# A change to a kernel

A Trainium2 kernel in Tile. Each change is traced through the code before it is run; then its result is given, and at the end why.

## The inputs

From the reference program:

~~~python
D_MODEL = 1024
BATCH = 1
SEQ = 128
DEPTH = 2
DEC_BATCH = 1
DEC_SEQ = 256
PAST_LEN = 128
GRID_W = 64
N_MIXERS = 2
N_ATTN_LAYERS = (DEPTH + 1) // 2
N_GMLP_LAYERS = DEPTH // 2
N_HEADS = 16
HEAD_DIM = D_MODEL // N_HEADS
NA_ROWS = 8
NA_COLS = 16
Q_BLOCK = 128
CHUNK = 128
GMLP_WIDTH = 2 * D_MODEL
GMLP_GROUPS = 16
GMLP_GROUP_DIM = GMLP_WIDTH // GMLP_GROUPS
FFN_DIM = 2816
CONV_W = 3
EPS = 1e-6
kernel_name = 'hybrid_natten_gmlp_diffusion_step'
_drawn_inputs = setup_inputs
def setup_inputs(seed: int = 0) -> dict:
    key = jax.random.key(seed)
    ks = jax.random.split(key, 24)
    D, E, F, G = D_MODEL, GMLP_WIDTH, FFN_DIM, GMLP_GROUPS
    nrm = jax.random.normal
    return {
        'x_prompt': nrm(ks[0], (BATCH, SEQ, D), jnp.float32),
        'x_sample': nrm(ks[1], (DEC_BATCH, DEC_SEQ, D), jnp.float32),
        'cache_k': nrm(ks[2], (DEC_BATCH, N_ATTN_LAYERS, N_HEADS, PAST_LEN, HEAD_DIM), jnp.float32),
        'cache_v': nrm(ks[3], (DEC_BATCH, N_ATTN_LAYERS, N_HEADS, PAST_LEN, HEAD_DIM), jnp.float32),
        'c': nrm(ks[4], (DEC_BATCH, D), jnp.float32),
        'c_ctx': nrm(ks[5], (D,), jnp.float32),
        'w_ada': nrm(ks[6], (DEPTH, D, 6 * D), jnp.float32) * D ** -0.5,
        'b_ada': nrm(ks[7], (DEPTH, 6 * D), jnp.float32) * 0.01,
        'norm_mix_g': 1.0 + 0.02 * nrm(ks[8], (DEPTH, D), jnp.float32),
        'norm_ffn_g': 1.0 + 0.02 * nrm(ks[9], (DEPTH, D), jnp.float32),
        'norm_final_g': 1.0 + 0.02 * nrm(ks[10], (D,), jnp.float32),
        'w_qkv': nrm(ks[11], (N_ATTN_LAYERS, D, 3 * D), jnp.float32) * D ** -0.5,
        'w_attn_out': nrm(ks[12], (N_ATTN_LAYERS, D, D), jnp.float32) * D ** -0.5,
        'rpb': 0.2 * nrm(ks[13], (N_ATTN_LAYERS, N_HEADS, 2 * NA_ROWS - 1, 2 * NA_COLS - 1), jnp.float32),
        'w_gmlp_in': nrm(ks[14], (N_GMLP_LAYERS, D, 2 * E), jnp.float32) * D ** -0.5,
        'g_gmlp_v': 1.0 + 0.02 * nrm(ks[15], (N_GMLP_LAYERS, E), jnp.float32),
        'w_spatial': nrm(ks[16], (N_GMLP_LAYERS, G, CHUNK, CHUNK), jnp.float32) * CHUNK ** -0.5,
        'b_spatial': 1.0 + 0.01 * nrm(ks[17], (N_GMLP_LAYERS, G, CHUNK), jnp.float32),
        'w_gmlp_out': nrm(ks[18], (N_GMLP_LAYERS, E, D), jnp.float32) * E ** -0.5,
        'w_ffn_up': nrm(ks[19], (DEPTH, D, 2 * F), jnp.float32) * D ** -0.5,
        'w_ffn_conv': nrm(ks[20], (DEPTH, CONV_W, 2 * F), jnp.float32) * CONV_W ** -0.5,
        'b_ffn_conv': 0.01 * nrm(ks[21], (DEPTH, 2 * F), jnp.float32),
        'w_ffn_down': nrm(ks[22], (DEPTH, F, D), jnp.float32) * F ** -0.5,
    }
def setup_inputs(seed=0):
    import zlib
    import numpy as np
    out = dict(_drawn_inputs(seed))
    spreads = {}
    factors = {'norm_mix_g': 3.261,
     'norm_ffn_g': 2.982,
     'norm_final_g': 24.02,
     'rpb': 22.872,
     'g_gmlp_v': 186.898,
     'b_spatial': 200.0,
     'b_ffn_conv': 7.213,
     'cache_k': 8.0,
     'cache_v': 8.0}
    for name, (base, spread) in spreads.items():
        noise = np.random.default_rng([zlib.crc32(name.encode()), seed]).standard_normal(out[name].shape)
        drawn = base * np.exp(spread * noise) if base else spread * noise
        out[name] = __import__('jax').numpy.asarray(drawn.astype(out[name].dtype))
    for name, factor in factors.items():
        out[name] = (out[name] * factor).astype(out[name].dtype)
    return out
~~~

## The kernel

This version passes the check below. Lines that stand in the diff are not repeated here, as marked.

~~~python
from contextlib import ExitStack
import concourse.bass as bass
import concourse.tile as tile
from concourse import mybir
from concourse.masks import make_identity
from concourse._compat import with_exitstack
F32 = mybir.dt.float32
F32R = mybir.dt.float32r
AF = mybir.ActivationFunctionType
ALU = mybir.AluOpType
AX = mybir.AxisListType
P = 128
D = 1024
KD = D // P
NPR = 128
NSA = 256
NT = NPR + NSA
GROUPS = ((0, 0, NPR), (1, NPR, NT))
HD = 64
NPAIR = 8
E2 = 2048
NG = 16
FF = 2816
KF = FF // P
EPS = 1e-6
NEG = -1e30
# ... lines 27 to 55 stand in the diff
    nc.gpsimd.dma_start(prm, prm_in)
    cond_s = cst.tile([P, KD, 32], F32, name="cond_s")
    nc.vector.memset(cond_s, 0.0)
    nc.scalar.activation(cond_s[:, :, 0:2], cond, AF.Silu)
    ident = cst.tile([P, P], F32, name="ident")
    make_identity(nc, ident)
    ones = cst.tile([P, P], F32, name="ones")
    nc.vector.memset(ones, 1.0)
    mhalf = cst.tile([P, 4], F32, name="mhalf")
# ... lines 65 to 88 stand in the diff
        nc.tensor.matmul(out, a[1], b[0], start=False, stop=stop)
    def split(hi, lo, src):
# ... lines 91 to 150 stand in the diff
                             start=True, stop=True)
        return R
# ... lines 153 to 181 stand in the diff
        for c, a, b in GROUPS:
            nc.vector.scalar_tensor_tensor(x[m][:, a:b], ps[:, a:b], mod(l, gate, m, c),
                                           x[m][:, a:b], ALU.mult, ALU.add)
        square(m)
    def wsel(w, k, s):
        return w[0][:, k, s], w[1][:, k, s]
    def attention(pool, wkp):
        mask = pool.tile([P, 64], F32, name="mask")
        nc.gpsimd.memset(mask, 0.0)
        for rr in range(2):
            mk = mask[64 * rr:64 * rr + 64]
            nc.gpsimd.affine_select(out=mk[:, 0:48], in_=mk[:, 0:48], pattern=[[1, 48]],
                                    compare_op=ALU.is_ge, fill=NEG, base=8,
                                    channel_multiplier=-1)
            nc.gpsimd.affine_select(out=mk[:, 16:64], in_=mk[:, 16:64], pattern=[[-1, 48]],
                                    compare_op=ALU.is_ge, fill=NEG, base=7 - 16,
# ... lines 198 to 230 stand in the diff
                                [[1, 64], [31, 6], [1, 64]]))
            bt = wkp.tile([P, 2, 6, 64], F32, name="bt", tag="bt", bufs=2)
# ... lines 233 to 289 stand in the diff
                for i, vv in enumerate((V[:, 1, vs], V[:, 2, vs], cv[:, vs])):
# ... lines 291 to 306 stand in the diff
        nc.scalar.activation(t, ps[:, :NT], AF.Identity, bias=col(O_CB + l * 44 + i), scale=cw[1])
        for _, a, b in GROUPS:
            nc.vector.scalar_tensor_tensor(t[:, a + 1:b], ps[:, a:b - 1], cw[0], t[:, a + 1:b],
                                           ALU.mult, ALU.add)
# ... lines 311 to 357 stand in the diff
        mv = pool.tile([P, 3, 2], F32, name="mv")
        mhi = [pool.tile([P, NT], F32R, name=f"mhi{g}") for g in range(NG)]
# ... lines 360 to 369 stand in the diff
            for b in range(3):
                d = vn[:, b, 512 * q:512 * q + 512]
                nc.scalar.activation(d, acc[b], AF.Gelu_apprx_tanh)
# ... lines 373 to 396 stand in the diff
            for b in range(3):
                nc.tensor.matmul(pm[:, b * P:b * P + P], vn[:, b, g * P:g * P + P],
                                 ws[:, g % 2, :], start=True, stop=True)
            m = wkp.tile([P, 3, P], F32, name="m", tag="m")
            nc.vector.scalar_tensor_tensor(
                m, pm[:, :NT].rearrange("p (b c) -> p b c", c=P), col(O_GV + g),
                bs[:, g % 2, :].unsqueeze(1).to_broadcast([P, 3, P]), ALU.mult, ALU.add)
# ... lines 404 to 439 stand in the diff
    import numpy as np
    A = {n: np.asarray(a) for n, a in inp.items()}
    def feat(a):
        a = a.reshape(a.shape[:-1] + (a.shape[-1] // P, P))
        return np.moveaxis(a, -1, 0)
    xx = np.concatenate([A["x_prompt"][0], A["x_sample"][0]], axis=0)
    xT = xx.T.reshape(KD, P, NT).transpose(1, 0, 2)
    cond = feat(np.stack([A["c_ctx"], A["c"][0]])).transpose(0, 2, 1)
    prm = np.concatenate([
        feat(A["norm_mix_g"]).reshape(P, -1), feat(A["norm_ffn_g"]).reshape(P, -1),
        feat(A["norm_final_g"]), feat(A["g_gmlp_v"][0]),
        feat(A["w_ffn_conv"]).reshape(P, -1), feat(A["b_ffn_conv"]).reshape(P, -1)], axis=1)
# ... lines 452 to 462 stand in the diff
    import numpy as np
    import concourse.bacc as bacc
    from concourse.bass_utils import run_bass_kernel_spmd
    nc = bacc.Bacc("TRN2", target_bir_lowering=False, num_devices=1)
    arrays, args = {}, []
    for name, a in _layout(inputs).items():
        a = np.ascontiguousarray(a)
        arrays[f"in_{name}"] = a
        args.append(nc.dram_tensor(f"in_{name}", a.shape, mybir.dt.from_np(a.dtype),
                                   kind="ExternalInput").ap())
    for name, shape in _OUTS:
        args.append(nc.dram_tensor(f"out_{name}", shape, F32, kind="ExternalOutput").ap())
    with tile.TileContext(nc) as tc:
        backbone(tc, *args)
    r = run_bass_kernel_spmd(nc, [arrays], core_ids=[0]).results[0]
    yT = r["out_yT"].transpose(1, 0, 2).reshape(D, NT)
    y = yT.T
    sk = r["out_skT"].reshape(2, HD, NPAIR, NPR).transpose(2, 0, 3, 1).reshape(1, 1, 16, NPR, HD)
    sv = r["out_sv"].reshape(NPR, 16, HD).transpose(1, 0, 2).reshape(1, 1, 16, NPR, HD)
    return (np.ascontiguousarray(y[:NPR])[None], np.ascontiguousarray(y[NPR:])[None],
            np.ascontiguousarray(sk), np.ascontiguousarray(sv))
~~~

## The check

Each version is built for the chip and then run in the instruction-level simulator with its race detector on. The run must end, and the outputs must be finite and agree with the reference within bounds. A version can fail by a data race, a semaphore race, a deadlock, NaN or inf, wrong values, a read of memory that it has not written, or a refusal by the build. The simulator fills memory that was never written with NaN and refuses most reads of bytes that still belong to an earlier tile. Tile gives a tile its slot at its first write; tiles of one tag take their slots in the order in which the code first writes them, while other ready work may be reordered; a deadlock over slots is found when the kernel is built. The race detector takes semaphore waits and drains, with what follows from them, as order. Queue order serves between TensorE's matmuls and transposes, except in the row-tile case below; on another engine it does not order a compute instruction's write after an earlier compute instruction's read, whatever the distance. It also counts as data races, when nothing orders them, two engines on one PSUM bank and 32-partition quadrant, reads included; two matmuls from different row tiles of one tiling mode into one bank and quadrant; and two Pool instructions in which different Q7 cores both read or both write the same 16 partitions, the cores being counted from each operand's start partition. A wait on an engine's compute instruction covers its earlier compute instructions. Most reads of SBUF or PSUM bytes last written under another tensor's name are refused, padding included.

## Change 1, to the kernel above

~~~diff
--- before.py
+++ after.py
@@ -27,29 +27,32 @@
 SM, CM, GM, SF, CF, GF = range(6)
 O_MIXG, O_FFNG, O_FIN, O_GV, O_CW, O_CB = 0, 16, 32, 40, 56, 320
 NPRM = 408
+ADA_BUFS = 4
 @with_exitstack
 def backbone(ctx: ExitStack, tc: tile.TileContext, xT_in, cond_in, b_ada_in, prm_in,
-             ckT_in, cv_in, wsT_in, bs_in, rpb_in, w_ada, w_qkv, w_o, w_gin, w_gout,
-             w_up, w_down, yT_out, skT_out, sv_out):
+             ckT_in, cv_in, wsT_in, bs_in, rpb_in, w_ada, w_ada0, w_qk, w_v, w_o, w_gu, w_gv,
+             w_gout, w_up, w_down, yT_out, skT_out, sv_out):
     nc = tc.nc
     PSUM = bass.MemoryType.PSUM
     cst = ctx.enter_context(tc.tile_pool(name="cst", bufs=1))
-    stg = ctx.enter_context(tc.tile_pool(name="stg", bufs=3))
-    whp = ctx.enter_context(tc.tile_pool(name="whp", bufs=3))
-    wlp = ctx.enter_context(tc.tile_pool(name="wlp", bufs=3))
+    stg = ctx.enter_context(tc.tile_pool(name="stg", bufs=5))
+    whp = ctx.enter_context(tc.tile_pool(name="whp", bufs=5))
+    wlp = ctx.enter_context(tc.tile_pool(name="wlp", bufs=5))
+    adp = ctx.enter_context(tc.tile_pool(name="adp", bufs=ADA_BUFS))
     hp = ctx.enter_context(tc.tile_pool(name="hp", bufs=1))
-    tmp = ctx.enter_context(tc.tile_pool(name="tmp", bufs=2))
+    tmp = ctx.enter_context(tc.tile_pool(name="tmp", bufs=1))
     ps_mm = ctx.enter_context(tc.tile_pool(name="ps_mm", bufs=3, space=PSUM))
     ps_sc = ctx.enter_context(tc.tile_pool(name="ps_sc", bufs=2, space=PSUM))
-    ps_tp = ctx.enter_context(tc.tile_pool(name="ps_tp", bufs=2, space=PSUM))
+    ps_ta = ctx.enter_context(tc.tile_pool(name="ps_ta", bufs=1, space=PSUM))
+    ps_tb = ctx.enter_context(tc.tile_pool(name="ps_tb", bufs=1, space=PSUM))
     ps_ad = ctx.enter_context(tc.tile_pool(name="ps_ad", bufs=1, space=PSUM))
     def bank(pool):
         return pool.tile([P, 512], F32, name="bank", tag="bank")
+    cond = cst.tile([P, KD, 2], F32, name="cond")
+    nc.sync.dma_start(cond, cond_in)
     x = [cst.tile([P, NT], F32, name=f"x{k}") for k in range(KD)]
     for k in range(KD):
-        nc.scalar.dma_start(x[k], xT_in[:, k, :])
-    cond = cst.tile([P, KD, 2], F32, name="cond")
-    nc.gpsimd.dma_start(cond, cond_in)
+        nc.sync.dma_start(x[k], xT_in[:, k, :])
     b_ada = cst.tile([P, 2, 48], F32, name="b_ada")
     nc.gpsimd.dma_start(b_ada, b_ada_in)
     prm = cst.tile([P, NPRM], F32, name="prm")
@@ -65,24 +68,17 @@
     nc.vector.memset(mhalf, -0.5)
     def col(o):
         return prm[:, o:o + 1]
-    def stage(src, a, b):
-        st = stg.tile([P, 2048], F32, name="st", tag="st")
-        v = st[:, :a * b].rearrange("p (a b) -> p a b", b=b)
-        nc.sync.dma_start(v, src)
-        return st, v
-    def load(src, a, b):
-        st, _ = stage(src, a, b)
-        hi = whp.tile([P, 2048], F32R, name="hi", tag="hi")
-        lo = wlp.tile([P, 2048], F32R, name="lo", tag="lo")
+    def load(src):
+        a, b = src.shape[1], src.shape[2]
         n = a * b
-        half = n // 2
-        for s in (slice(0, half), slice(half, n)):
-            nc.scalar.copy(hi[:, s], st[:, s])
-            nc.vector.tensor_tensor(lo[:, s], st[:, s], hi[:, s].bitcast(F32), ALU.subtract)
+        st = stg.tile([P, 1024], F32, name="st", tag="st")
+        hi = whp.tile([P, 1024], F32R, name="hi", tag="hi")
+        nc.sync.dma_start(st[:, :n].rearrange("p (a b) -> p a b", b=b), src)
+        lo = wlp.tile([P, 1024], F32R, name="lo", tag="lo")
+        nc.scalar.copy(hi[:, :n], st[:, :n])
+        nc.vector.tensor_tensor(lo[:, :n], st[:, :n], hi[:, :n].bitcast(F32), ALU.subtract)
         return (hi[:, :n].rearrange("p (a b) -> p a b", b=b),
                 lo[:, :n].rearrange("p (a b) -> p a b", b=b))
-    def load_cols(w, c0, n=256, k0=0, kn=KD):
-        return load(w[k0 * P:(k0 + kn) * P, c0:c0 + n].rearrange("(k p) n -> p k n", p=P), kn, n)
     def mac(out, a, b, start, stop):
         nc.tensor.matmul(out, a[0], b[0], start=start, stop=False)
         nc.tensor.matmul(out, a[0], b[1], start=False, stop=False)
@@ -91,60 +87,100 @@
         nc.scalar.copy(hi, src)
         nc.vector.tensor_tensor(lo, src, hi.bitcast(F32), ALU.subtract)
     mods = [cst.tile([P, 6, KD, 2], F32, name=f"mod{l}") for l in range(2)]
-    def ada_piece(l, pc):
+    def ada_evac(pa, n):
+        sb = tmp.tile([P, 256], F32, name="ada_sb", tag="ada_sb")
+        nc.scalar.copy(sb[:, :n], pa[:, :n])
+        tp = bank(ps_tb)
+        for b in range(n // P):
+            nc.tensor.transpose(tp[:, b * P:(b + 1) * P], sb[:, b * P:(b + 1) * P], ident)
+        return tp[:, :n]
+    def gain(l, pc, ks):
+        g = (O_MIXG if pc == CM else O_FFNG) + 8 * l
+        n = ks.stop - ks.start
+        nc.vector.scalar_tensor_tensor(
+            mods[l][:, pc, ks], mods[l][:, pc, ks], 1.0,
+            prm[:, g + ks.start:g + ks.stop].unsqueeze(2).to_broadcast([P, n, 2]),
+            ALU.add, ALU.mult)
+    def ada_block(cb):
         pa = bank(ps_ad)
         for s in range(4):
-            _, v = stage(w_ada[l, s * 256:(s + 1) * 256, pc * D:(pc + 1) * D]
-                         .rearrange("(k p) n -> p k n", p=P), 2, D)
+            st = stg.tile([P, 1024], F32, name="st", tag="st")
+            v = st.rearrange("p (a b) -> p a b", b=512)
+            nc.sync.dma_start(v, w_ada0[cb, s])
             for kk in range(2):
                 k = 2 * s + kk
                 for j in range(4):
-                    nc.tensor.matmul(pa[32 * j:32 * j + 32, 0:256], cond_s[:, k, :],
-                                     v[:, kk, 256 * j:256 * j + 256],
-                                     start=(k == 0), stop=(k == KD - 1),
-                                     tile_position=(0, 32 * j))
-        sb = tmp.tile([P, 256], F32, name="ada_sb", tag="ada_sb", bufs=1)
-        nc.scalar.copy(sb, pa[:, 0:256])
-        tp = bank(ps_tp)
-        for b in range(2):
-            nc.tensor.transpose(tp[:, b * P:(b + 1) * P], sb[:, b * P:(b + 1) * P], ident)
+                    nc.tensor.matmul(pa[32 * j:32 * j + 32, 0:P], cond_s[:, k, :],
+                                     v[:, kk, P * j:P * j + P], start=(k == 0),
+                                     stop=(k == KD - 1), tile_position=(0, 32 * j))
+        tp = ada_evac(pa, P)
+        ks = slice(2 * cb, 2 * cb + 2)
         nc.vector.tensor_tensor(
-            mods[l][:, pc].rearrange("p (j b) c -> p j b c", b=2),
-            tp[:, 0:256].rearrange("p (b j r) -> p j b r", b=2, r=32)[:, :, :, 0:2],
-            b_ada[:, l, pc * 8:pc * 8 + 8].rearrange("p (j b) -> p j b", b=2)
-            .unsqueeze(3).to_broadcast([P, 4, 2, 2]), ALU.add)
-        if pc in (CM, CF):
-            g = O_MIXG if pc == CM else O_FFNG
-            nc.vector.scalar_tensor_tensor(
-                mods[l][:, pc], mods[l][:, pc], 1.0,
-                prm[:, g + 8 * l:g + 8 * l + 8].unsqueeze(2).to_broadcast([P, KD, 2]),
-                ALU.add, ALU.mult)
+            mods[0][:, 0:2, ks], tp.rearrange("p (q j r) -> p q j r", q=2, r=32)[:, :, :, 0:2],
+            b_ada[:, 0, 0:16].rearrange("p (q j) -> p q j", q=2)[:, :, ks]
+            .unsqueeze(3).to_broadcast([P, 2, 2, 2]), ALU.add)
+        gain(0, CM, ks)
+    class Ada:
+        def __init__(self):
+            order = [(0, GM), (0, SF), (0, CF), (0, GF), (1, SM), (1, CM), (1, GM), (1, SF),
+                     (1, CF), (1, GF)]
+            self.todo = [(l, pc, k) for l, pc in order for k in range(KD)]
+            self.ready = []
+            self.pa = None
+        def load(self, n):
+            for _ in range(n):
+                if len(self.ready) == ADA_BUFS:
+                    return
+                l, pc, k = self.todo.pop(0)
+                t = adp.tile([P, D], F32, name="adw", tag="adw")
+                nc.sync.dma_start(t, w_ada[l, k * P:(k + 1) * P, pc * D:(pc + 1) * D])
+                self.ready.append((l, pc, k, t))
+        def run(self, n):
+            for _ in range(n):
+                if not self.ready:
+                    self.load(1)
+                self.one(*self.ready.pop(0))
+        def one(self, l, pc, k, t):
+            if k == 0:
+                self.pa = bank(ps_ad)
+            for j in range(4):
+                nc.tensor.matmul(self.pa[32 * j:32 * j + 32, 0:256], cond_s[:, k, :],
+                                 t[:, 256 * j:256 * j + 256], start=(k == 0),
+                                 stop=(k == KD - 1), tile_position=(0, 32 * j))
+            if k == KD - 1:
+                tp = ada_evac(self.pa, 256)
+                nc.vector.tensor_tensor(
+                    mods[l][:, pc].rearrange("p (j b) c -> p j b c", b=2),
+                    tp.rearrange("p (b j r) -> p j b r", b=2, r=32)[:, :, :, 0:2],
+                    b_ada[:, l, pc * 8:pc * 8 + 8].rearrange("p (j b) -> p j b", b=2)
+                    .unsqueeze(3).to_broadcast([P, 4, 2, 2]), ALU.add)
+                if pc in (CM, CF):
+                    gain(l, pc, slice(0, KD))
+    ada = Ada()
     def mod(l, pc, k, c):
         return mods[l][:, pc, k, c:c + 1]
-    class Sq:
-        pass
-    sq = Sq()
-    sq.acc = cst.tile([P, NT], F32, name="sqacc")
+    sq = {}
     def square(k):
         if k == 0:
-            nc.scalar.activation(sq.acc, x[k], AF.Square)
+            sq["acc"] = tmp.tile([P, NT], F32, name="sqacc", tag="sqacc")
+            nc.scalar.activation(sq["acc"], x[k], AF.Square)
             return
-        t = tmp.tile([P, NT], F32, name="sqt", tag="sqt")
+        t = tmp.tile([P, NT], F32, name="t384", tag="t384", bufs=2)
         nc.scalar.activation(t, x[k], AF.Square)
         if k < KD - 1:
-            nc.vector.tensor_tensor(sq.acc, sq.acc, t, ALU.add)
+            nc.vector.tensor_tensor(sq["acc"], sq["acc"], t, ALU.add)
         else:
-            sq.last = t
+            sq["last"] = t
     def rms():
-        ss = bank(ps_tp)
-        for i, src in enumerate((sq.acc, sq.last)):
+        ss = bank(ps_tb)
+        for i, src in enumerate((sq["acc"], sq["last"])):
             for b in range(3):
                 nc.tensor.matmul(ss[:, 2 * b:2 * b + 2], src[:, b * P:(b + 1) * P], ones[:, 0:2],
                                  start=(i == 0 and b == 0), stop=(i == 1 and b == 2))
-        v = tmp.tile([P, 4], F32, name="rv", tag="rv")
+        v = tmp.tile([P, 4], F32, name="rv", tag="rv", bufs=2)
         r = rsqrt(ss[:, 0:6].rearrange("p (b c) -> p b c", c=2)[:, :, 0], v[:, 0:3], 1.0 / D)
-        dg = tmp.tile([P, NT], F32, name="dg", tag="dg", bufs=1)
-        R = bank(ps_tp)
+        dg = tmp.tile([P, NT], F32, name="dg", tag="dg")
+        R = bank(ps_tb)
         for b in range(3):
             nc.vector.tensor_scalar(dg[:, b * P:(b + 1) * P], ident, r[:, b:b + 1], None, ALU.mult)
             nc.tensor.matmul(R[:, b * P:(b + 1) * P], ones, dg[:, b * P:(b + 1) * P],
@@ -153,29 +189,31 @@
     def rsqrt(src, v, scale):
         n = v.shape[1]
         nc.vector.tensor_scalar(v, src, scale, EPS, ALU.mult, ALU.add)
-        y = tmp.tile([P, 4], F32, name="ry", tag="ry")[:, :n]
+        y = tmp.tile([P, 4], F32, name="ry", tag="ry", bufs=2)[:, :n]
         nc.gpsimd.tensor_tensor(y, v, mhalf[:, :n], ALU.pow)
-        t = tmp.tile([P, 4], F32, name="rt", tag="rt")[:, :n]
+        t = tmp.tile([P, 4], F32, name="rt", tag="rt", bufs=2)[:, :n]
         nc.vector.tensor_tensor(t, y, y, ALU.mult)
         nc.vector.tensor_tensor(t, t, v, ALU.mult)
         nc.vector.tensor_scalar(t, t, -0.5, 1.5, ALU.mult, ALU.add)
-        r = tmp.tile([P, 4], F32, name="rr", tag="rr")[:, :n]
+        r = tmp.tile([P, 4], F32, name="rr", tag="rr", bufs=2)[:, :n]
         nc.vector.tensor_tensor(r, y, t, ALU.mult)
         return r
     hhi = [hp.tile([P, NT], F32R, name=f"hhi{k}") for k in range(KD)]
     hlo = [hp.tile([P, NT], F32R, name=f"hlo{k}") for k in range(KD)]
+    def modulated(l, shift, scale, k, R):
+        u = tmp.tile([P, NT], F32, name="t384", tag="t384", bufs=2)
+        for c, a, b in GROUPS:
+            nc.vector.scalar_tensor_tensor(u[:, a:b], x[k][:, a:b], mod(l, scale, k, c),
+                                           R[:, a:b], ALU.mult, ALU.mult)
+            nc.scalar.activation(hhi[k][:, a:b], u[:, a:b], AF.Identity,
+                                 bias=mod(l, shift, k, c))
+            nc.vector.scalar_tensor_tensor(hlo[k][:, a:b], u[:, a:b], mod(l, shift, k, c),
+                                           hhi[k][:, a:b].bitcast(F32),
+                                           ALU.add, ALU.subtract)
     def norm_mod(l, shift, scale):
         R = rms()
         for k in range(KD):
-            u = tmp.tile([P, NT], F32, name="nu", tag="nu")
-            for c, a, b in GROUPS:
-                nc.vector.scalar_tensor_tensor(u[:, a:b], x[k][:, a:b], mod(l, scale, k, c),
-                                               R[:, a:b], ALU.mult, ALU.mult)
-                nc.scalar.activation(hhi[k][:, a:b], u[:, a:b], AF.Identity,
-                                     bias=mod(l, shift, k, c))
-                nc.vector.scalar_tensor_tensor(hlo[k][:, a:b], u[:, a:b], mod(l, shift, k, c),
-                                               hhi[k][:, a:b].bitcast(F32),
-                                               ALU.add, ALU.subtract)
+            modulated(l, shift, scale, k, R)
     def h(k, s=slice(0, NT)):
         return hhi[k][:, s], hlo[k][:, s]
     def residual(l, gate, m, ps):
@@ -198,33 +236,51 @@
                                     channel_multiplier=1)
         V = pool.tile([P, 3, D], F32, name="V")
         cv = pool.tile([P, D], F32, name="cv")
-        nc.gpsimd.dma_start(cv, cv_in)
         ohi = [pool.tile([P, NT], F32R, name=f"ohi{t}") for t in range(NPAIR)]
         olo = [pool.tile([P, NT], F32R, name=f"olo{t}") for t in range(NPAIR)]
-        for half in range(2):
-            acc = [bank(ps_mm) for _ in range(3)]
-            for s in range(2):
-                w = load_cols(w_qkv, 2 * D + 512 * half, 512, 4 * s, 4)
-                for kk in range(4):
-                    k = 4 * s + kk
-                    for b in range(3):
-                        mac(acc[b], h(k, slice(b * P, (b + 1) * P)), wsel(w, kk, slice(0, 512)),
-                            k == 0, k == KD - 1)
-            for b in range(3):
-                nc.scalar.copy(V[:, b, 512 * half:512 * half + 512], acc[b])
+        for k in range(KD):
+            square(k)
+        R = tmp.tile([P, NT], F32, name="R0", tag="dg")
+        nc.scalar.copy(R, rms()[:, :NT])
+        acc = [bank(q) for q in (ps_mm, ps_mm, ps_mm, ps_sc, ps_sc, ps_ta)]
+        for k in range(KD):
+            if k % 2 == 0:
+                ada_block(k // 2)
+            modulated(0, SM, CM, k, R)
+            w = load(w_v[k])
+            for half in range(2):
+                for b in range(3):
+                    mac(acc[3 * half + b], h(k, slice(b * P, (b + 1) * P)),
+                        wsel(w, half, slice(0, 512)), k == 0, k == KD - 1)
+        for b in range(3):
+            for half in range(2):
+                nc.scalar.copy(V[:, b, 512 * half:512 * half + 512], acc[3 * half + b])
         nc.gpsimd.dma_start(sv_out, V[:, 0, :])
-        wq = wk = None
-        for t in range(NPAIR):
-            if t % 2 == 0:
-                wk = load_cols(w_qkv, D + P * t)
-                wq = load_cols(w_qkv, P * t)
-            c = slice((t % 2) * P, (t % 2) * P + P)
+        nc.sync.dma_start(cv, cv_in)
+        allm = slice(0, P)
+        def keys(t):
             kT = wkp.tile([P, 512], F32, name="kT", tag="kT", bufs=3)
-            nc.gpsimd.dma_start(kT[:, NT:512], ckT_in[:, t, :])
-            btr = wkp.tile([P, 2, 6, 64], F32, name="btr", tag="btr", bufs=2)
+            nc.sync.dma_start(kT[:, NT:512], ckT_in[:, t, :])
+            w = load(w_qk[1, t])
+            pk = bank(ps_mm)
+            for k in range(KD):
+                mac(pk[:, :NT], wsel(w, k, allm), h(k), k == 0, k == KD - 1)
+            nc.scalar.copy(kT[:, 0:NT], pk[:, :NT])
+            nc.gpsimd.dma_start(skT_out[:, t, :], kT[:, 0:NPR])
+            return kT
+        def queries(t):
+            w = load(w_qk[0, t])
+            pq = bank(ps_mm)
+            for k in range(KD):
+                mac(pq[:, :NT], wsel(w, k, allm), h(k), k == 0, k == KD - 1)
+            qT = wkp.tile([P, NT], F32, name="qT", tag="qT", bufs=3)
+            nc.scalar.activation(qT, pq[:, :NT], AF.Copy, scale=HD ** -0.5)
+            return qT
+        def bias(t):
+            btr = wkp.tile([P, 2, 6, 64], F32, name="btr", tag="btr", bufs=1)
             for rr in range(2):
                 for hh in range(2):
-                    nc.gpsimd.dma_start(
+                    nc.sync.dma_start(
                         btr[64 * rr:64 * rr + 64, hh],
                         bass.AP(rpb_in.tensor,
                                 rpb_in.offset + (2 * t + hh) * 465 + (5 - rr) * 31 - 48,
@@ -233,57 +289,54 @@
             nc.vector.tensor_tensor(bt.rearrange("p h s c -> p (h s) c"),
                                     btr.rearrange("p h s c -> p (h s) c")[:, :, ::-1],
                                     mask.unsqueeze(1).to_broadcast([P, 12, 64]), ALU.add)
-            pk = bank(ps_mm)
-            for k in range(KD):
-                mac(pk[:, :NT], wsel(wk, k, c), h(k), k == 0, k == KD - 1)
-            nc.scalar.copy(kT[:, 0:NT], pk[:, :NT])
-            nc.gpsimd.dma_start(skT_out[:, t, :], kT[:, 0:NPR])
-            pq = bank(ps_mm)
-            for k in range(KD):
-                mac(pq[:, :NT], wsel(wq, k, c), h(k), k == 0, k == KD - 1)
-            qT = wkp.tile([P, NT], F32, name="qT", tag="qT", bufs=3)
-            nc.scalar.activation(qT, pq[:, :NT], AF.Copy, scale=HD ** -0.5)
-            pv = None
+            return bt
+        def softmax(dst, s, nm, st):
+            sm, rs = st[:, 2:3], st[:, 3:4]
+            nc.scalar.activation(dst, s, AF.Exp, bias=nm, accum_out=sm)
+            nc.vector.reciprocal(rs, sm)
+            nc.vector.tensor_scalar(dst, dst, rs, None, ALU.mult)
+        def scores(t, hh, qT, kT, bt):
+            hs = slice(64 * hh, 64 * hh + 64)
+            pr = wkp.tile([P, 2, NT], F32, name="pr", tag="pr", bufs=4)
+            pc = wkp.tile([P, NPR], F32, name="pc", tag="pc", bufs=4)
+            st = wkp.tile([P, 3, 4], F32, name="st", tag="st", bufs=4)
+            for b in range(2):
+                sc = bank(ps_sc)
+                nc.tensor.matmul(sc[:, :NT], qT[hs, NPR + b * P:NPR + b * P + P],
+                                 kT[hs, NPR:512], start=True, stop=True)
+                if b == 0:
+                    nc.tensor.matmul(sc[:, NT:512], qT[hs, 0:NPR], kT[hs, 0:NPR],
+                                     start=True, stop=True)
+                m1, nm = st[:, b, 0:1], st[:, b, 1:2]
+                nc.vector.tensor_tensor_reduce(
+                    sc[:, 0:NSA], sc[:, 0:NSA],
+                    bt[:, hh, 2 - 2 * b:6 - 2 * b, :].rearrange("p s c -> p (s c)"),
+                    1.0, -3e38, ALU.add, ALU.max, m1)
+                nc.vector.tensor_reduce(nm, sc[:, NSA:NT], AX.X, ALU.max, negate=True)
+                nc.vector.scalar_tensor_tensor(nm, m1, -1.0, nm, ALU.mult, ALU.min)
+                softmax(pr[:, b, :], sc[:, :NT], nm, st[:, b])
+                if b == 0:
+                    nm = st[:, 2, 1:2]
+                    nc.vector.tensor_reduce(nm, sc[:, NT:512], AX.X, ALU.max, negate=True)
+                    softmax(pc, sc[:, NT:512], nm, st[:, 2])
+            return pr, pc
+        def values(t, ps):
+            pv = bank(ps_mm)
             for hh in range(2):
+                pr, pc = ps[hh]
                 hs = slice(64 * hh, 64 * hh + 64)
-                pr = wkp.tile([P, 2, NT], F32, name="pr", tag="pr", bufs=2)
-                pc = wkp.tile([P, NPR], F32, name="pc", tag="pc", bufs=2)
-                st = wkp.tile([P, 3, 4], F32, name="st", tag="st", bufs=3)
-                for b in range(3):
-                    sc = bank(ps_sc)
-                    m1, nm, sm, rs = (st[:, b, i:i + 1] for i in range(4))
-                    if b < 2:
-                        nc.tensor.matmul(sc[:, :NT], qT[hs, NPR + b * P:NPR + b * P + P],
-                                         kT[hs, NPR:512], start=True, stop=True)
-                        nc.vector.tensor_tensor_reduce(
-                            sc[:, 0:NSA], sc[:, 0:NSA],
-                            bt[:, hh, 2 - 2 * b:6 - 2 * b, :].rearrange("p s c -> p (s c)"),
-                            1.0, -3e38, ALU.add, ALU.max, m1)
-                        nc.vector.tensor_reduce(nm, sc[:, NSA:NT], AX.X, ALU.max, negate=True)
-                        nc.vector.scalar_tensor_tensor(nm, m1, -1.0, nm, ALU.mult, ALU.min)
-                        dst, n = pr[:, b, :], NT
-                    else:
-                        nc.tensor.matmul(sc[:, :NPR], qT[hs, 0:NPR], kT[hs, 0:NPR],
-                                         start=True, stop=True)
-                        nc.vector.tensor_reduce(nm, sc[:, :NPR], AX.X, ALU.max, negate=True)
-                        dst, n = pc, NPR
-                    nc.scalar.activation(dst, sc[:, :n], AF.Exp, bias=nm, accum_out=sm)
-                    nc.vector.reciprocal(rs, sm)
-                    nc.vector.tensor_scalar(dst, dst, rs, None, ALU.mult)
                 pT = wkp.tile([P, 896], F32, name="pT", tag="pT", bufs=2)
-                ta = bank(ps_tp)
+                ta = bank(ps_ta)
                 for kb in range(2):
                     for b in range(2):
                         o = kb * 256 + b * P
                         nc.tensor.transpose(ta[:, o:o + P], pr[:, b, kb * P:kb * P + P], ident)
                 nc.vector.tensor_copy(pT[:, 0:512], ta)
-                tb = bank(ps_tp)
+                tb = bank(ps_tb)
                 for b in range(2):
                     nc.tensor.transpose(tb[:, b * P:b * P + P], pr[:, b, 256:384], ident)
                 nc.tensor.transpose(tb[:, 256:384], pc, ident)
                 nc.scalar.copy(pT[:, 512:896], tb[:, :384])
-                if hh == 0:
-                    pv = bank(ps_mm)
                 vs = slice(P * t + 64 * hh, P * t + 64 * hh + 64)
                 nc.tensor.matmul(pv[hs, 0:NPR], V[:, 0, vs], pT[:, 768:896], start=True, stop=True,
                                  tile_position=(0, 64 * hh))
@@ -291,16 +344,40 @@
                     nc.tensor.matmul(pv[hs, NPR:NT], vv, pT[:, 256 * i:256 * i + 256],
                                      start=(i == 0), stop=(i == 2), tile_position=(0, 64 * hh))
             split(ohi[t], olo[t], pv[:, :NT])
-            if t < 4:
-                ada_piece(0, (GM, SF, CF, GF)[t])
-        for s in range(4):
-            w = load_cols(w_o, 256 * s)
-            for mm in range(2):
-                po = bank(ps_mm)
-                for k in range(KD):
-                    mac(po[:, :NT], wsel(w, k, slice(mm * P, mm * P + P)), (ohi[k], olo[k]),
-                        k == 0, k == KD - 1)
-                residual(0, GM, 2 * s + mm, po)
+        kT, qT, bt = keys(0), queries(0), bias(0)
+        old = None
+        for t in range(NPAIR):
+            new = [scores(t, 0, qT, kT, bt)]
+            if t < NPAIR - 1:
+                kT2 = keys(t + 1)
+                bt2 = bias(t + 1)
+            new.append(scores(t, 1, qT, kT, bt))
+            if t < NPAIR - 1:
+                qT, kT, bt = queries(t + 1), kT2, bt2
+            if old is not None:
+                values(t - 1, old)
+            old = new
+            ada.load(3)
+            ada.run(3)
+        head = []
+        for m in range(KD):
+            if m > 3:
+                ada.load(1)
+            w = load(w_o[m])
+            po = bank(ps_mm)
+            for k in range(KD):
+                if m < 2 and k == KD - 1:
+                    head.append((w, po))
+                    break
+                mac(po[:, :NT], wsel(w, k, allm), (ohi[k], olo[k]), k == 0, k == KD - 1)
+            if m == 1:
+                values(NPAIR - 1, old)
+                for i in range(2):
+                    w, po = head[i]
+                    mac(po[:, :NT], wsel(w, KD - 1, allm), (ohi[-1], olo[-1]), False, True)
+                    residual(0, GM, i, po)
+            elif m > 1:
+                residual(0, GM, m, po)
     def conv(l, i, ps, wkp, tag):
         t = wkp.tile([P, NT], F32, name=tag, tag=tag)
         cw = [col(O_CW + (l * 3 + j) * 44 + i) for j in range(3)]
@@ -311,47 +388,44 @@
             nc.vector.scalar_tensor_tensor(t[:, a:b - 1], ps[:, a + 1:b], cw[2], t[:, a:b - 1],
                                            ALU.mult, ALU.add)
         return t
-    def ffn(l, pool, wkp, fill):
+    def ffn(l, pool, wkp, up_fill):
         ahi = [pool.tile([P, NT], F32R, name=f"ahi{i}") for i in range(KF)]
         alo = [pool.tile([P, NT], F32R, name=f"alo{i}") for i in range(KF)]
-        for s in range(KF // 2):
-            wg = load_cols(w_up[l], 256 * s)
-            wv = load_cols(w_up[l], FF + 256 * s)
-            cols = (slice(0, P), slice(P, 2 * P))
-            if s == 0:
-                pool4 = (ps_mm, ps_mm, ps_sc, ps_sc)
-                ps = [bank(q) for q in pool4]
+        allm = slice(0, P)
+        def gate(i, pg, pv):
+            g = conv(l, i, pg, wkp, "cg")
+            v = conv(l, KF + i, pv, wkp, "cv")
+            nc.scalar.activation(g, g, AF.Silu)
+            nc.vector.tensor_tensor(g, g, v, ALU.mult)
+            split(ahi[i], alo[i], g)
+        w = [load(w_up[l, i]) for i in (0, KF, 1, KF + 1)]
+        ps = [bank(q) for q in (ps_mm, ps_mm, ps_sc, ps_sc)]
+        for k in range(KD):
+            for i in range(4):
+                mac(ps[i][:, :NT], wsel(w[i], k, allm), h(k), k == 0, k == KD - 1)
+        for i in range(2):
+            gate(i, ps[2 * i], ps[2 * i + 1])
+        for i in range(2, KF):
+            pool2 = ps_mm if i % 2 else ps_sc
+            pg, pv = bank(pool2), bank(pool2)
+            for q, j in ((pg, i), (pv, KF + i)):
+                w = load(w_up[l, j])
                 for k in range(KD):
-                    for i in range(4):
-                        mac(ps[i][:, :NT], wsel((wg, wv)[i % 2], k, cols[i // 2]), h(k),
-                            k == 0, k == KD - 1)
-            for mm in range(2):
-                i = 2 * s + mm
-                if s == 0:
-                    pg, pv = ps[2 * mm], ps[2 * mm + 1]
-                else:
-                    pg, pv = bank(ps_mm if mm else ps_sc), bank(ps_mm if mm else ps_sc)
-                    for q, w in ((pg, wg), (pv, wv)):
-                        for k in range(KD):
-                            mac(q[:, :NT], wsel(w, k, cols[mm]), h(k), k == 0, k == KD - 1)
-                g = conv(l, i, pg, wkp, "cg")
-                v = conv(l, KF + i, pv, wkp, "cv")
-                nc.scalar.activation(g, g, AF.Silu)
-                nc.vector.tensor_tensor(g, g, v, ALU.mult)
-                split(ahi[i], alo[i], g)
-            if s in fill:
-                ada_piece(*fill[s])
-        for s in range(4):
-            ps = [bank(ps_mm), bank(ps_sc)]
+                    mac(q[:, :NT], wsel(w, k, allm), h(k), k == 0, k == KD - 1)
+            gate(i, pg, pv)
+            if up_fill:
+                ada.load(1)
+                ada.run(1)
+        for m in range(KD):
+            if up_fill and m > 3:
+                ada.load(1)
+            ps = bank(ps_mm if m % 2 else ps_sc)
             for k0, kn in ((0, 8), (8, 8), (16, 6)):
-                w = load_cols(w_down[l], 256 * s, 256, k0, kn)
-                for mm in range(2):
-                    for kk in range(kn):
-                        k = k0 + kk
-                        mac(ps[mm][:, :NT], wsel(w, kk, slice(mm * P, mm * P + P)),
-                            (ahi[k], alo[k]), k == 0, k == KF - 1)
-            for mm in range(2):
-                residual(l, GF, 2 * s + mm, ps[mm])
+                w = load(w_down[l, m, :, k0:k0 + kn, :])
+                for kk in range(kn):
+                    k = k0 + kk
+                    mac(ps[:, :NT], wsel(w, kk, allm), (ahi[k], alo[k]), k == 0, k == KF - 1)
+            residual(l, GF, m, ps)
     def gmlp(pool, wkp):
         vn = pool.tile([P, 3, E2], F32, name="vn")
         bst = pool.tile([P, 3, 4, 6], F32, name="bst")
@@ -360,10 +434,10 @@
         mlo = [pool.tile([P, NT], F32R, name=f"mlo{g}") for g in range(NG)]
         for q in range(4):
             acc = [bank(ps_mm) for _ in range(3)]
-            for s in range(2):
-                w = load_cols(w_gin, E2 + 512 * q, 512, 4 * s, 4)
-                for kk in range(4):
-                    k = 4 * s + kk
+            for s in range(4):
+                w = load(w_gv[q, s])
+                for kk in range(2):
+                    k = 2 * s + kk
                     for b in range(3):
                         mac(acc[b], h(k, slice(b * P, (b + 1) * P)), wsel(w, kk, slice(0, 512)),
                             k == 0, k == KD - 1)
@@ -373,24 +447,23 @@
                 nc.vector.bn_stats(bst[:, b, q, :], d)
         for b in range(3):
             nc.vector.bn_aggr(mv[:, b, :], bst[:, b])
-        rstd = rsqrt(mv[:, :, 1], tmp.tile([P, 4], F32, name="rv", tag="rv")[:, 0:3], 1.0)
+        rstd = rsqrt(mv[:, :, 1], tmp.tile([P, 4], F32, name="rv", tag="rv", bufs=2)[:, 0:3], 1.0)
         for q in range(4):
             for b in range(3):
                 d = vn[:, b, 512 * q:512 * q + 512]
                 nc.vector.tensor_scalar(d, d, mv[:, b, 0:1], rstd[:, b:b + 1],
                                         ALU.subtract, ALU.mult)
-        w = None
+        allm = slice(0, P)
         for g in range(NG):
+            w = load(w_gu[g])
             if g % 2 == 0:
-                w = load_cols(w_gin, P * g)
                 ws = wkp.tile([P, 2, P], F32, name="ws", tag="ws")
                 nc.gpsimd.dma_start(ws, wsT_in[:, g:g + 2, :])
                 bs = wkp.tile([P, 2, P], F32, name="bs", tag="bs")
                 nc.gpsimd.dma_start(bs, bs_in[g:g + 2, :].partition_broadcast(P))
             pu = bank(ps_mm)
             for k in range(KD):
-                mac(pu[:, :NT], wsel(w, k, slice((g % 2) * P, (g % 2) * P + P)), h(k),
-                    k == 0, k == KD - 1)
+                mac(pu[:, :NT], wsel(w, k, allm), h(k), k == 0, k == KD - 1)
             u = wkp.tile([P, NT], F32, name="u", tag="u")
             nc.scalar.activation(u, pu[:, :NT], AF.Gelu_apprx_tanh)
             pm = bank(ps_sc)
@@ -404,36 +477,35 @@
             m2 = m.rearrange("p b c -> p (b c)")
             nc.vector.tensor_tensor(m2, m2, u, ALU.mult)
             split(mhi[g], mlo[g], m2)
-        for s in range(4):
-            ps = [bank(ps_mm), bank(ps_sc)]
+            ada.load(1)
+            ada.run(2 if g < 4 else 1)
+        for m in range(KD):
+            if m > 3:
+                ada.load(1)
+            ps = bank(ps_mm if m % 2 else ps_sc)
             for k0 in (0, 8):
-                w = load_cols(w_gout, 256 * s, 256, k0)
-                for mm in range(2):
-                    for kk in range(KD):
-                        k = k0 + kk
-                        mac(ps[mm][:, :NT], wsel(w, kk, slice(mm * P, mm * P + P)),
-                            (mhi[k], mlo[k]), k == 0, k == NG - 1)
-            for mm in range(2):
-                residual(1, GM, 2 * s + mm, ps[mm])
-    ada_piece(0, SM)
-    ada_piece(0, CM)
-    for k in range(KD):
-        square(k)
-    norm_mod(0, SM, CM)
+                w = load(w_gout[m, :, k0:k0 + 8, :])
+                for kk in range(KD):
+                    k = k0 + kk
+                    mac(ps[:, :NT], wsel(w, kk, allm), (mhi[k], mlo[k]), k == 0, k == NG - 1)
+            residual(1, GM, m, ps)
     with tc.tile_pool(name="att", bufs=1) as pool, tc.tile_pool(name="attw", bufs=2) as wkp:
         attention(pool, wkp)
     norm_mod(0, SF, CF)
+    ada.run(4)
     with tc.tile_pool(name="ffn0", bufs=1) as pool, tc.tile_pool(name="ffn0w", bufs=2) as wkp:
-        ffn(0, pool, wkp, {3 + i: (1, i) for i in range(6)})
+        ffn(0, pool, wkp, True)
     norm_mod(1, SM, CM)
+    ada.run(4)
     with tc.tile_pool(name="gm", bufs=1) as pool, tc.tile_pool(name="gmw", bufs=2) as wkp:
         gmlp(pool, wkp)
     norm_mod(1, SF, CF)
+    ada.run(8)
     with tc.tile_pool(name="ffn1", bufs=1) as pool, tc.tile_pool(name="ffn1w", bufs=2) as wkp:
-        ffn(1, pool, wkp, {})
+        ffn(1, pool, wkp, False)
     R = rms()
     for k in range(KD):
-        y = tmp.tile([P, NT], F32, name="y", tag="nu")
+        y = tmp.tile([P, NT], F32, name="t384", tag="t384", bufs=2)
         nc.vector.scalar_tensor_tensor(y, x[k], col(O_FIN + k), R[:, :NT], ALU.mult, ALU.mult)
         nc.sync.dma_start(yT_out[:, k, :], y)
 def _layout(inp):
@@ -452,11 +524,23 @@
     ckT = A["cache_k"][0, 0].reshape(NPAIR, 2, P, HD).transpose(1, 3, 0, 2).reshape(P, NPAIR, P)
     cv = A["cache_v"][0, 0].transpose(1, 0, 2).reshape(P, D)
     wsT = A["w_spatial"][0].transpose(2, 0, 1)
+    def units(w):
+        k, m = w.shape
+        return w.reshape(k // P, P, m // P, P).transpose(2, 1, 0, 3)
+    w_qkv, w_gin, w_ada = A["w_qkv"][0], A["w_gmlp_in"][0], A["w_ada"]
+    w_ada0 = w_ada[0, :, :2 * D].reshape(4, 2, P, 2, 4, 256).transpose(4, 0, 2, 1, 3, 5)
     return {
         "xT": xT, "cond": cond, "b_ada": feat(A["b_ada"]), "prm": prm, "ckT": ckT, "cv": cv,
-        "wsT": wsT, "bs": A["b_spatial"][0], "rpb": A["rpb"][0, :, :, ::-1], "w_ada": A["w_ada"],
-        "w_qkv": A["w_qkv"][0], "w_o": A["w_attn_out"][0], "w_gin": A["w_gmlp_in"][0],
-        "w_gout": A["w_gmlp_out"][0], "w_up": A["w_ffn_up"], "w_down": A["w_ffn_down"],
+        "wsT": wsT, "bs": A["b_spatial"][0], "rpb": A["rpb"][0, :, :, ::-1], "w_ada": w_ada,
+        "w_ada0": w_ada0.reshape(4, 4, P, 2, 512),
+        "w_qk": units(w_qkv[:, :2 * D]).reshape(2, NPAIR, P, KD, P),
+        "w_v": w_qkv[:, 2 * D:].reshape(KD, P, 2, 512),
+        "w_o": units(A["w_attn_out"][0]),
+        "w_gu": units(w_gin[:, :E2]),
+        "w_gv": w_gin[:, E2:].reshape(4, 2, P, 4, 512).transpose(3, 0, 2, 1, 4),
+        "w_gout": units(A["w_gmlp_out"][0]),
+        "w_up": np.stack([units(w) for w in A["w_ffn_up"]]),
+        "w_down": np.stack([units(w) for w in A["w_ffn_down"]]),
     }
 _OUTS = (("yT", (P, KD, NT)), ("skT", (P, NPAIR, NPR)), ("sv", (P, D)))
 def kernel(**inputs):
~~~

### Trace

1. Hunks in order.
- Header: `ADA_BUFS = 4`, new weight arguments, stg/whp/wlp go to 5 slots, pool `adp` is new, `tmp` defaults to one slot, `ps_tp` is split into `ps_ta` and `ps_tb`. The cond and x loads move to sync.
- `load`: 1024-element units instead of 2048.
- `ada_piece` becomes `ada_evac`, `gain`, `ada_block` and the class `Ada`. sqacc moves to `tmp`, and sqt, nu and y share tag "t384".
- `modulated` is factored out.
- Attention: V is built k by k over six banks. `keys`, `queries`, `bias`, `scores` and `values` are pipelined, and the w_o loop defers k=7 for m<2.
- ffn and gmlp use 128-column units and ada fill. The driver calls `ada.run`. `_layout` reorders weights.

2. Argument order. `_layout` gives ..., rpb, w_ada, w_ada0, w_qk, w_v, w_o, w_gu, w_gv, w_gout, w_up, w_down. The signature lists the same names in that order.

3. Layouts. `units` yields (m, p, k, n), so `w_o[m]` is [128,8,128]. `w_qk[1,t]` is unit 8+t, columns D+128t, the keys; index 0 gives the queries. `w_v[k]` is [128,2,512]. `w_gv[q,s]` is p, kk, 512 with k=2s+kk. `w_up[l,KF+i]` starts at column FF+128i. `w_down[l,m,:,16:22,:]` gives n=768, and only `[:, :n]` is converted and read, so no unwritten bytes are touched.

4. `ada_block` values. w_ada0 is (cb,s,p,kk,q·256+c). For j, `P * j` selects q=j//2 and half j%2. pa rows 32j..32j+31 all come from the 32 columns of cond_s, so 128x128 is fully written. After one transpose, tp column is 64q+32j'+r, which matches `"p (q j r) -> p q j r"`. The destination `mods[0][:, 0:2, ks]` has k=2cb+j', and b_ada is sliced the same way. Shapes are all [128,2,2,2]. Each column tile starts its own quadrant at k=0, so no `first_mm` clears another's bits. `gain(0, CM, ks)` reads two gains at `O_MIXG+ks.start`. The values agree with the old formula.

5. Does `todo.pop(0)` ever meet an empty list, or is a piece late? todo holds 80.
- Attention: 8×3=24 run, GM, SF and CF complete. GM ends at t=2, before the residuals. m=4..7 preload 4.
- `ada.run(4)`: 28. ffn0, i=2..21: 20 more, 48. GF (24..31) ends at i=5, before `residual(l, GF...)`. Pieces SM and CM of layer 1 end exactly at 48. Preload to 52.
- `ada.run(4)`: 52. gmlp: 4·2+12=20, giving 72. GM ends within the first trips; SF and CF end at 72. Preload to 76.
- `ada.run(8)`: four ready, four loaded, 80. ffn1 passes False.
The list empties exactly and is never popped again.

6. adp slots. `load` returns at four ready tiles, and a ready tile leaves the list only as its matmuls are issued. A fifth write therefore always follows the readers of the oldest. `self.pa` keeps the sole ps_ad bank between calls; `ada_block` finished before any `one`, and nothing else uses it.

7. ps_tb has one bank. In `rms`, ss is read by `rsqrt` before dg and so before R. In attention R is copied to SBUF by `nc.scalar.copy(R, rms()[:, :NT])`, which frees the bank for `ada_block`. Later, `norm_mod` reads R for all k, and only then do `ada.run` calls reach `ada_evac`. No tile is read after its successor is written.

8. Tag "dg" has one slot and R0 shares it. `tmp.tile(... name="R0")` stands before `rms()`, but the first write of R0 is the copy after rms has used its own dg. The slot is taken at first write, so the order is dg, then R0. No `rms` runs while R0 is live.

9. Tag t384, two slots: `sq["last"]` is written at k=7 and read in the next `rms` before `modulated` makes a tile. sqacc has one slot; the next `square(0)` comes in a residual after that rms. In the w_o loop the residual order is 0,1,2..7, so `square` sees k in order.

10. PSUM count: 3+2+1+1+1=8. The V loop takes mm×3, sc×2 and ta×1, while ada uses ad and tb. Fits.

11. Attention pipeline. At trip t=3, pr holds the two tiles of t=2 and two of t=3, four slots. `values(2, old)` is traced before scores(4,0) writes a fifth; the same holds for pc. bt: t and t+1, two slots. btr is consumed inside `bias`. kT and qT have three. At t=7 no new keys are made and values(6) runs. In w_o, po0, po1 and then pv use ps_mm's three banks; po0 and po1 stay open until `mac(..., False, True)`, which adds k=7 after `split(ohi[7]...)`. Their bits are in other banks than pv. Their w tiles are two of five slots.

12. Is one bank safe in `scores`, b=0? Both matmuls start with `start=True` in disjoint columns and neither accumulates afterwards, so clearing bits is harmless; both use the same row tile `hs`. Next, VectorE writes columns 0:256, ScalarE's Exp reads 0:384, and VectorE reduces 384:512 of that bank. The last pair is read against read, with no data dependence. Bank tracking on a tensor serialises any same-bank pair of two engines, so the reduce waits for Exp. Row tiles 0 and 64 reuse a bank only after its readers release it. For b=1, columns 384:512 are never read.

13. Moved DMAs. The rpb read from sync is a plain fp32 copy with 64 outer steps and 384 runs, far below the descriptor limit. Its highest index is 15·465+155−48+63+155+63=7363, inside 7440. The lowest is 76.

14. Space, in bytes per partition. cst: 64+12288+384+1632+1024+512+512+32+768=17216. stg/whp/wlp: 61440. adp: 16384. hp: 24576. tmp: 1024+1536+3072+1536+256=7424. Outer sum: 127040.
- att: 256+12288+4096+24576=41216; attw: 6144+4608+3072+6144+12288+2048+256+7168=41728. Total 209984.
- ffn: 67584+6144, total 200768.
- gm: 24576+288+32+49152=74048, gmw 10240, total 211328.
The Trainium skill's SBUF page gives 224−16 KiB, about 208 KiB=212992. gmlp leaves 1664 bytes. The earlier code's gmlp sum is 126016+84288=210304, so growth is 1024. It fits, with a thin margin.

15. ffn start: four loads within five slots; banks mm,mm,sc,sc. i=2 takes both ps_sc banks after gate(1) is traced, and i=3 takes ps_mm. In gmlp, acc takes three mm; pu and pm then rotate. No circular holding appears.

16. Weighing. No fault was found. The riskiest new access is the VectorE reduce of `sc[:, NT:512]` beside the ScalarE Exp on the same bank, closed by the bank-level ordering of step 12. The second is the gmlp space margin, closed by 211328 < 212992. The forecast is a pass.

Verdict before the run: it passes the check (chance of passing: 84 in 100).

### Result

The version passed the check.

## Why change 1 passed

A near version was refused by the build:

~~~text
ValueError: Not enough space for pool "gmw" with 10 kb per partition, max_allocated=0 in MemoryType.SB. There was 1.96875 kb per partition left
  Pool allocated at kernel.py:462
  line 522, in kernel: backbone(tc, *args)
~~~

From that version to this one (the hunks that bear on the fault; 9 others are left out):

~~~diff
--- before.py
+++ after.py
@@ -28,5 +28,5 @@
 O_MIXG, O_FFNG, O_FIN, O_GV, O_CW, O_CB = 0, 16, 32, 40, 56, 320
 NPRM = 408
-ADA_BUFS = 6
+ADA_BUFS = 4
 @with_exitstack
 def backbone(ctx: ExitStack, tc: tile.TileContext, xT_in, cond_in, b_ada_in, prm_in,
@@ -36,6 +36,7 @@
     PSUM = bass.MemoryType.PSUM
     cst = ctx.enter_context(tc.tile_pool(name="cst", bufs=1))
-    stg = ctx.enter_context(tc.tile_pool(name="stg", bufs=9))
-    whp = ctx.enter_context(tc.tile_pool(name="whp", bufs=6))
+    stg = ctx.enter_context(tc.tile_pool(name="stg", bufs=5))
+    whp = ctx.enter_context(tc.tile_pool(name="whp", bufs=5))
+    wlp = ctx.enter_context(tc.tile_pool(name="wlp", bufs=5))
     adp = ctx.enter_context(tc.tile_pool(name="adp", bufs=ADA_BUFS))
     hp = ctx.enter_context(tc.tile_pool(name="hp", bufs=1))
@@ -236,10 +237,9 @@
         V = pool.tile([P, 3, D], F32, name="V")
         cv = pool.tile([P, D], F32, name="cv")
-        nc.gpsimd.dma_start(cv, cv_in)
         ohi = [pool.tile([P, NT], F32R, name=f"ohi{t}") for t in range(NPAIR)]
         olo = [pool.tile([P, NT], F32R, name=f"olo{t}") for t in range(NPAIR)]
         for k in range(KD):
             square(k)
-        R = tmp.tile([P, NT], F32, name="R0", tag="R0")
+        R = tmp.tile([P, NT], F32, name="R0", tag="dg")
         nc.scalar.copy(R, rms()[:, :NT])
         acc = [bank(q) for q in (ps_mm, ps_mm, ps_mm, ps_sc, ps_sc, ps_ta)]
~~~

The tight place is SBUF while `gm` and `gmw` are open.

This version, per partition: outer pools 127040 bytes, `gm` 74048, `gmw` 10240, in all 211328. The near version has the same `gm` and `gmw`. Its `stg` of 9 and `whp` of 6 slots equal this version's 5+5+5, since it has no `wlp` pool: 61440 bytes both times. It differs by `ADA_BUFS = 6`, two more 4096-byte slots, and by `tag="R0"`, another 1536 bytes.

The message leaves 1.96875 kb, 2016 bytes, for a pool of 10240, so 8224 are missing. `ADA_BUFS = 4` alone returns 8192, 32 too few. With `tag="dg"` the return is 9728, and 1504 bytes remain.

Sharing the slot is sound: R0 is first written by `nc.scalar.copy(R, rms()[:, :NT])`, after that call's matmuls on dg, and no later `rms` runs before the last `modulated(0, SM, CM, k, R)`.

The deciding rule comes from the message: a pool must fit in what the open pools leave.

On a chip. No chip run of this version is shown, and a pass in the simulator leaves that open.

The trace in hindsight. Step 14 decided it, with step 8 for the shared slot. Its pool sums recount correctly, but "gmlp leaves 1664 bytes" is false: the message implies 2016+8192+1536−10240 = 1504. The bound in step 16, "211328 < 212992", is likewise wrong; the message implies 212832, 160 bytes below the Trainium skill's approximate 208 KiB in its page on SBUF. Nothing printed accounts for those 160 bytes. The pass settles the space doubt, the adp rotation and, for the checker, the bank shared by Exp and the reduce in step 12.

To carry over. When a change reshapes slot counts across pools, add up the tightest nested scope in bytes, including tags merged or split; here the cut in `ADA_BUFS` alone would have missed by 32 bytes. Calibrate the limit by a build message where one exists, since a page's figure may be approximate.
